# A change to a kernel

A Trainium2 kernel in Tile. Each change is traced through the code before it is run; then its result is given, and at the end why.

## The inputs

From the reference program:

~~~python
D_MODEL = 1024
BATCH = 1
SEQ = 1024
DEPTH = 1
CHUNK = 64
NORM_EPS = 1e-6
BRANCH_WIDTH = D_MODEL // 2
N_BRANCH = 3
GLA_HEADS = 4
GLA_DK = BRANCH_WIDTH // GLA_HEADS
GLA_DV = BRANCH_WIDTH // GLA_HEADS
GLA_RANK = 16
GLA_GATE_NORM = 16.0
S5_GROUP_CH = 16
S5_GROUPS = BRANCH_WIDTH // S5_GROUP_CH
S5_STATE = 64
S5_WIDTH = S5_GROUPS * S5_GROUP_CH
ML_HEADS = 4
ML_DH = BRANCH_WIDTH // ML_HEADS
ML_CONV = 4
D_FF = 2816
FFN_CONV = 3
GLA_QK = GLA_HEADS * GLA_DK
GLA_V = GLA_HEADS * GLA_DV
ML_W = ML_HEADS * ML_DH
IN_SPLITS = (GLA_QK, GLA_QK, GLA_V, GLA_RANK, GLA_V, S5_WIDTH,
             ML_W, ML_W, ML_W, ML_HEADS, ML_HEADS, ML_W, N_BRANCH * D_MODEL)
D_IN = sum(IN_SPLITS)
SPLIT_POINTS = tuple(int(v) for v in np.cumsum(IN_SPLITS)[:-1])
kernel_name = "hybrid_gla_s5_mlstm_convffn"
~~~

The reference program's inputs, by name, type and shape:

~~~text
x: float32 [1, 1024, 1024]
norm_mix_pre: float32 [1, 1024]
norm_mix_post: float32 [1, 1024]
norm_ffn_pre: float32 [1, 1024]
norm_ffn_post: float32 [1, 1024]
w_in: float32 [1, 1024, 7704]
gla_w_gk: float32 [1, 16, 512]
gla_b_gk: float32 [1, 512]
gla_norm: float32 [1, 128]
gla_w_proj: float32 [1, 512, 1024]
s5_a_re: float32 [1, 32, 64]
s5_a_im: float32 [1, 32, 64]
s5_log_dt: float32 [1, 32]
s5_b_re: float32 [1, 32, 64, 16]
s5_b_im: float32 [1, 32, 64, 16]
s5_c_re: float32 [1, 32, 16, 64]
s5_c_im: float32 [1, 32, 16, 64]
s5_d: float32 [1, 32, 16]
s5_w_glu: float32 [1, 512, 512]
s5_b_glu: float32 [1, 512]
s5_w_proj: float32 [1, 512, 1024]
ml_conv_w: float32 [1, 4, 1024]
ml_conv_b: float32 [1, 1024]
ml_b_i: float32 [1, 4]
ml_b_f: float32 [1, 4]
ml_w_proj: float32 [1, 512, 1024]
w_out: float32 [1, 1024, 1024]
ffn_w_up: float32 [1, 1024, 2816]
ffn_w_gate: float32 [1, 1024, 2816]
ffn_conv_w: float32 [1, 3, 2816]
ffn_conv_b: float32 [1, 2816]
ffn_w_down: float32 [1, 2816, 1024]
~~~

## The kernel

This version passes the check below. Parts that the changes do not touch are left out, as marked.

~~~python
import math
from contextlib import ExitStack
import concourse.bass as bass
import concourse.tile as tile
from concourse import mybir
from concourse._compat import with_exitstack
from concourse.masks import make_identity
F32 = mybir.dt.float32
F32R = mybir.dt.float32r
I32 = mybir.dt.int32
AF = mybir.ActivationFunctionType
ALU = mybir.AluOpType
AX = mybir.AxisListType
PSUM = bass.MemoryType.PSUM
DRAM = bass.MemoryType.DRAM
S = 1024
D = 1024
W = 512
RAW = 1
H = 4
DH = 128
DFF = 2816
NF = DFF // 128
EPS = 1e-6
C_Q, C_K, C_V, C_LR, C_R, C_SU = 0, 512, 1024, 1536, 1552, 2064
C_MQ, C_MK, C_MV, C_MI, C_MF, C_MO, C_G = 2576, 3088, 3600, 4112, 4116, 4120, 4632
@with_exitstack
def hybrid_layer(ctx: ExitStack, tc: tile.TileContext, a, out, dbg=None):
    nc = tc.nc
    pe, dve, act, pool, sync = nc.tensor, nc.vector, nc.scalar, nc.gpsimd, nc.sync
    const = ctx.enter_context(tc.tile_pool(name="const", bufs=1))
    wpool = ctx.enter_context(tc.tile_pool(name="w", bufs=2))
    small = ctx.enter_context(tc.tile_pool(name="small", bufs=4))
    ps2 = ctx.enter_context(tc.tile_pool(name="ps2", bufs=2, space=PSUM))
    ps1 = ctx.enter_context(tc.tile_pool(name="ps1", bufs=1, space=PSUM))
    dram = ctx.enter_context(tc.tile_pool(name="dram", bufs=1, space=DRAM))
    def big():
        return ps2.tile([128, 2, 512], F32, tag="z", name="z")
    def bank(shape):
        return ps1.tile(shape, F32, tag="m", name="m", bufs=3)
    def bank2(shape):
        return ps1.tile(shape, F32, tag="q", name="q", bufs=1)
    ident = const.tile([128, 128], F32, name="ident")
    make_identity(nc, ident)
    neghalf = const.tile([128, 8], F32, name="neghalf")
    pool.memset(neghalf, -0.5)
    pow_ins = []
    def rstd_of(ssq, n, width):
        r = small.tile([128, n], F32, tag="rstd", name="rstd")
        pool.tensor_scalar(r, ssq, 1.0 / width, EPS, op0=ALU.mult, op1=ALU.add)
        pow_ins.append(pool.tensor_tensor(r, r, neghalf[:, 0:n], op=ALU.pow))
        return r
    def after(first, then):
        tc.add_manual_dep(first.ins, then.ins.name,
                          mybir.DependencyInfo(mybir.DependencyClass.NoSync, mybir.DependencyReason.DATA),
                          reason="order")
    def split(hi, lo, src):
        act.copy(hi, src)
        dve.tensor_tensor(lo, src, hi.bitcast(F32), op=ALU.subtract)
    def load_w(srcs, rows, cols, step=0):
        raw = wpool.tile([128, rows, cols], F32, tag="raw", name="raw", bufs=RAW)
        hi = wpool.tile([128, rows, cols], F32R, tag="hi", name="hi")
        lo = wpool.tile([128, rows, cols], F32R, tag="lo", name="lo")
        for dst, src in srcs(raw):
            sync.dma_start(dst, src)
        for k in range(0, rows, step or rows):
            ks = slice(k, k + (step or rows))
            split(hi[:, ks, :], lo[:, ks, :], raw[:, ks, :])
        return hi, lo
    def col_tiles(w, cols):
        n = len(cols)
        return load_w(
            lambda raw: [
                (raw[:, :, i * 128:(i + 1) * 128],
                 w[:, c:c + 128].rearrange("(k p) c -> p k c", p=128))
                for i, c in enumerate(cols)
            ],
            w.shape[0] // 128, n * 128)
    def wide_tile(w, c0, n):
        return load_w(lambda raw: [(raw, w[:, c0:c0 + n].rearrange("(k p) c -> p k c", p=128))],
                      w.shape[0] // 128, n)
    def chan_major(wt, i, xh, xl, split_n=False):
        hi, lo = wt
        nk = hi.shape[1]
        ps = big()
        c = slice(i * 128, (i + 1) * 128)
        for ns in (((0,), (1,)) if split_n else ((0, 1),)):
            for k in range(nk):
                for p, (l, r) in enumerate(((hi, xh), (hi, xl), (lo, xh))):
                    for n in ns:
                        pe.matmul(ps[:, n, :], l[:, k, c], r(k, n),
                                  start=(k == 0 and p == 0), stop=(k == nk - 1 and p == 2))
        return ps
    def flat(ps):
        return ps.rearrange("p a b -> p (a b)")
    v_dram = [dram.tile([8, 128, W], F32, name=f"v{b}") for b in range(2)]
    su_dram = dram.tile([8, 128, W], F32, name="su")
    y_dram = [dram.tile([128, S], F32, name=f"y{j}") for j in range(4)]
    mg_dram = [dram.tile([128, S], F32, name=f"mg{j}") for j in range(8)]
    o_dram = [[dram.tile([128, S], F32, name=f"o{b}_{j}") for j in range(H)] for b in range(3)]
    x1_dram = [dram.tile([128, D], F32, name=f"x1_{i}") for i in range(8)]
    phase1 = ExitStack()
    up = phase1.enter_context(tc.tile_pool(name="u", bufs=1))
    uh = up.tile([128, 8, S], F32R, name="uh")
    ul = up.tile([128, 8, S], F32R, name="ul")
    evp = phase1.enter_context(tc.tile_pool(name="ev", bufs=2))
    s5p = phase1.enter_context(tc.tile_pool(name="s5", bufs=1))
    mc = phase1.enter_context(tc.tile_pool(name="mc", bufs=1))
    gp = phase1.enter_context(tc.tile_pool(name="g", bufs=14))
    def g(shape, dt=F32):
        return gp.tile(shape, dt, tag="g", name="g")
    def q4(shape):
        return s5p.tile(shape, F32, tag="q4", name="q4", bufs=9)
    def u_hi(k, n):
        return uh[:, k, n * 512:(n + 1) * 512]
    def u_lo(k, n):
        return ul[:, k, n * 512:(n + 1) * 512]
    w_in = a["w_in"][0]
    def transpose_split(src, hi_of, lo_of):
        for hf in range(2):
            ps = bank([128, 4, 128])
            for k in range(4):
                pe.transpose(ps[:, k, :], src[:, (hf * 4 + k) * 128:(hf * 4 + k + 1) * 128], ident)
            act.copy(hi_of(hf), ps)
            dve.tensor_tensor(lo_of(hf), ps, hi_of(hf).bitcast(F32), op=ALU.subtract)
    def tok_mm(wt, i, lhs, put, c0):
        hi, lo = wt
        ps = big()[:, 0, 0:hi.shape[2]]
        for k in range(8):
            for p, (l, r) in enumerate(((uh, hi), (ul, hi), (uh, lo))):
                pe.matmul(ps, lhs(l, k, i), r[:, k, :],
                          start=(k == 0 and p == 0), stop=(k == 7 and p == 2))
        put(i, c0, ps)
    def tok_lhs(l, k, i):
        return l[:, k, i * 128:(i + 1) * 128]
    def su_lhs(l, k, j):
        return l[:, k, j::8]
    def put_dram(dst):
        def put(i, c0, ps):
            n = min(ps.shape[1], W - c0)
            t = evp.tile([128, n], F32, tag="ev", name="ev")
            act.copy(t, ps[:, 0:n])
            sync.dma_start(dst[i, :, c0:c0 + n], t)
            if n < ps.shape[1]:
                act.copy(lif[:, i, :], ps[:, n:])
        return put
    lif = mc.tile([128, 8, 24], F32, name="lif")
    VN = 268
    def load_x(i):
        xt = g([128, D])
        for hf in range(2):
            c = slice(hf * 512, (hf + 1) * 512)
            sync.dma_start(xt[:, c], a["x"][0, i * 128:(i + 1) * 128, c])
        return xt
    ones = mc.tile([128, 128], F32, name="ones")
    pool.memset(ones, 1.0)
    grow = g([1, D])
    sync.dma_start(grow, a["norm_mix_pre"][0:1, :])
    xts = [load_x(0)]
    vw = [load_w(lambda raw: [(raw[:, k:k + 2, :],
                               w_in[k * 128:(k + 2) * 128, C_V:C_V + VN].rearrange("(k p) c -> p k c", p=128))
                              for k in range(0, 8, 2)], 8, VN, 2)]
    xts += [load_x(i) for i in range(1, 3)]
    gain = g([128, D])
    for hf in range(2):
        ps = bank([128, 512])
        pe.matmul(ps, ones[0:1, :], grow[:, hf * 512:(hf + 1) * 512], start=True, stop=True)
        act.copy(gain[:, hf * 512:(hf + 1) * 512], ps)
    for i in range(10):
        if i < 8:
            xt = xts[i]
            xn = g([128, D])
            ssq = small.tile([128, 1], F32, tag="ssq", name="ssq")
            act.activation(xn, xt, AF.Square, accum_out=ssq)
            r = rstd_of(ssq, 1, D)
            dve.scalar_tensor_tensor(out=xn, in0=xt, scalar=r[:, 0:1], in1=gain,
                                     op0=ALU.mult, op1=ALU.mult)
            t = slice(i * 128, (i + 1) * 128)
            transpose_split(xn, lambda hf: uh[:, hf * 4:hf * 4 + 4, t],
                            lambda hf: ul[:, hf * 4:hf * 4 + 4, t])
            if i + 3 < 8:
                xts.append(load_x(i + 3))
            if i == 0:
                vw.append(load_w(lambda raw: [
                    (raw[:, :, 0:260], w_in[:, C_V + VN:C_V + VN + 260].rearrange("(k p) c -> p k c", p=128)),
                    (raw[:, :, 260:268], w_in[:, C_MI:C_MI + 8].rearrange("(k p) c -> p k c", p=128))], 8, VN, 2))
            tok_mm(vw[0], i, tok_lhs, put_dram(v_dram[0]), 0)
        if i >= 2:
            tok_mm(vw[1], i - 2, tok_lhs, put_dram(v_dram[0]), VN)
    triu = mc.tile([128, 128], F32, name="triu")
    pool.affine_select(triu, ones, pattern=[[1, 128]], compare_op=ALU.is_ge, fill=0.0,
                       base=0, channel_multiplier=-1)
    sgn = mc.tile([128, 1], F32, name="sgn")
    pool.memset(sgn[0:64], 1.0)
    pool.memset(sgn[64:128], -1.0)
    sgnpi = mc.tile([128, 1], F32, name="sgnpi")
    twopi = 2.0 * math.pi * (1.0 - 2.0 ** -22)
    pool.memset(sgnpi[0:64], twopi)
    pool.memset(sgnpi[64:128], -twopi)
    rows = g([64, 128])
    pool.memset(rows, 0.0)
    sync.dma_start(rows[0:32], a["ml_conv_w"][0].rearrange("t (j p) -> (t j) p", p=128))
    sync.dma_start(rows[32:40], a["ml_conv_b"][0].rearrange("(j p) -> j p", p=128))
    sync.dma_start(rows[40:44], a["gla_b_gk"][0].rearrange("(j p) -> j p", p=128))
    sync.dma_start(rows[44:48], a["s5_b_glu"][0].rearrange("(j p) -> j p", p=128))
    sync.dma_start(rows[48:49], a["gla_norm"])
    ps = bank([128, 64])
    pe.transpose(ps, rows, ident[0:64, 0:64])
    cols = mc.tile([128, 64], F32, name="cols")
    dve.tensor_copy(cols, ps)
    ngk = mc.tile([128, 4], F32, name="ngk")
    dve.tensor_scalar(ngk, ps[:, 40:44], -1.0, None, op0=ALU.mult)
    half = mc.tile([128, 64], F32, name="half")
    dve.tensor_scalar(half, ps, 0.5, None, op0=ALU.mult)
    frow = g([88, 128])
    sync.dma_start(frow[0:66], a["ffn_conv_w"][0].rearrange("t (j p) -> (t j) p", p=128))
    sync.dma_start(frow[66:88], a["ffn_conv_b"][0].rearrange("(j p) -> j p", p=128))
    ps = bank([128, 88])
    pe.transpose(ps, frow, ident[0:88, 0:88])
    fcol = const.tile([128, 88], F32, name="fcol")
    dve.tensor_copy(fcol, ps)
    cmask = mc.tile([128, S], mybir.dt.bfloat16, name="cmask")
    pool.memset(cmask, 1.0)
    pool.memset(cmask.rearrange("p (c l) -> p c l", l=64)[:, :, 0:1], 0.0)
    pmask = g([128, 128])
    pool.tensor_copy(pmask, triu)
    pool.memset(pmask[0:64, 64:128], 0.0)
    imask = mc.tile([128, 1, 128], I32, name="imask")
    dve.tensor_copy(imask[:, 0, :], pmask)
    scz_t = g([128, 2, 4, 128])
    pool.memset(scz_t, 0.0)
    lrx = g([128, S], F32R)
    pool.memset(lrx.bitcast(F32), 0.0)
    for e in range(2):
        ps = bank([16, 4, 128])
        for q in range(4):
            pe.transpose(ps[:, q, :], lif[:, e * 4 + q, 0:16], ident)
        t = slice(e * 512, (e + 1) * 512)
        z = ps.rearrange("p a b -> p (a b)")
        act.copy(lrx[0:16, t], z)
        act.copy(lrx[64:80, t], z)
        dve.tensor_tensor(lrx[32:48, t], z, lrx[0:16, t].bitcast(F32), op=ALU.subtract)
    wgr = g([128, W])
    pool.memset(wgr, 0.0)
    for o in (0, 32, 64):
        sync.dma_start(wgr[o:o + 16, :], a["gla_w_gk"][0])
    wg = mc.tile([128, W], F32R, name="wg")
    wgl = g([128, W], F32R)
    split(wg, wgl, wgr)
    dve.tensor_copy(wg[64:96, :], wgl[64:96, :].bitcast(F32))
    def gla_gates(h):
        ps = big()
        for n in range(2):
            pe.matmul(ps[:, n, :], wg[:, h * 128:(h + 1) * 128], lrx[:, n * 512:(n + 1) * 512],
                      start=True, stop=True)
        z = flat(ps)
        bias = cols[:, 40 + h:41 + h]
        ax, mn, b = g([128, S]), g([128, S]), g([128, S])
        dve.tensor_scalar(mn, z, bias, 0.0, op0=ALU.add, op1=ALU.min)
        dve.scalar_tensor_tensor(out=ax, in0=mn, scalar=2.0, in1=z, op0=ALU.mult, op1=ALU.subtract)
        act.activation(ax, ax, AF.Exp, bias=ngk[:, h:h + 1])
        act.activation(ax, ax, AF.Ln, bias=1.0)
        dve.tensor_tensor(mn, mn, ax, op=ALU.subtract)
        dve.tensor_tensor_scan(b, cmask, mn, 0.0, op0=ALU.mult, op1=ALU.add)
        b3 = b.rearrange("p (c l) -> p c l", l=64)
        dve.tensor_tensor(mn.rearrange("p (c l) -> p c l", l=64),
                          b3[:, :, 63:64].to_broadcast([128, 16, 64]), b3, op=ALU.subtract)
        act.activation(ax, b, AF.Exp, scale=1.0 / 16)
        dec = small.tile([128, 16], F32, tag="dec", name="dec")
        act.copy(dec, ax[:, 63::64])
        act.activation(b, b, AF.Exp, scale=-1.0 / 16)
        act.activation(mn, mn, AF.Exp, scale=1.0 / 16)
        return ax, b, mn, dec
    def silu2(ps):
        t = g([128, S])
        act.activation(t, flat(ps), AF.Tanh, scale=0.5)
        dve.scalar_tensor_tensor(out=t, in0=t, scalar=1.0, in1=flat(ps), op0=ALU.add, op1=ALU.mult)
        return t
    def gla_inner(h, E, r2):
# ... lines 280 to 282 left out
        kt = g([128, 8, 128])
        for hf in range(2):
            ps = bank([128, 4, 128])
            for q in range(4):
                pr = hf * 4 + q
                pe.transpose(ps[:, q, :], kd[:, pr * 128:(pr + 1) * 128], ident)
            act.copy(kt[:, hf * 4:hf * 4 + 4, :], ps)
        for hf in range(2):
            ps = bank([128, 4, 128])
            for q in range(4):
                t = slice((hf * 4 + q) * 128, (hf * 4 + q + 1) * 128)
                pe.matmul(ps[:, q, :], ki[:, t], qd[:, t], start=True, stop=True)
            dve.copy_predicated(scz_t[:, hf], imask.to_broadcast([128, 4, 128]), ps)
        yield
        st = [g([128, 8, 128]) for _ in range(2)]
        pool.memset(st[0][:, 0, :], 0.0)
        for c in range(15):
# ... lines 300 to 302 left out
            pe.matmul(kv[:, c % 4, :], kt[p0:p0 + 64, pr, :], vt[p0:p0 + 64, pr, :],
                      start=True, stop=True)
            dve.scalar_tensor_tensor(
                out=st[(c + 1) // 8][:, (c + 1) % 8, :], in0=st[c // 8][:, c % 8, :],
                scalar=dec[:, c:c + 1], in1=kv[:, c % 4, :], op0=ALU.mult, op1=ALU.add)
        os_ = [g([128, 2, 4, 128]) for _ in range(2)]
        for hf in range(2):
            pa = bank([128, 4, 128])
            for q in range(4):
                pe.matmul(pa[:, q, :], scz_t[:, hf, q, :], vt[:, hf * 4 + q, :], start=True, stop=True)
            act.copy(os_[hf][:, 0], pa)
        yield
        yield
        for hf in range(2):
            oo, sq = os_[hf][:, 0], os_[hf][:, 1]
            pb = bank([128, 4, 128])
            for q in range(4):
                for e in range(2):
                    c = (hf * 4 + q) * 2 + e
                    pe.matmul(pb[e * 64:(e + 1) * 64, q, :], qd[:, c * 64:(c + 1) * 64],
                              st[c // 8][:, c % 8, :], start=True, stop=True)
            dve.tensor_tensor(oo, oo, pb, op=ALU.add)
            pool.tensor_tensor(sq, oo, oo, op=ALU.mult)
            ssq = small.tile([128, 4], F32, tag="ssq4", name="ssq4")
            dve.tensor_reduce(ssq, sq, axis=AX.X, op=ALU.add)
            rs = rstd_of(ssq, 4, DH)
            dve.tensor_tensor(oo, oo, rs.unsqueeze(2).to_broadcast([128, 4, 128]), op=ALU.mult)
        yield
        for hf in range(2):
            po = bank([128, 4, 128])
            for q in range(4):
                pe.transpose(po[:, q, :], os_[hf][:, 0, q, :], ident)
            t = slice(hf * 512, (hf + 1) * 512)
            dve.scalar_tensor_tensor(out=r2[0][:, t], in0=po.rearrange("p a b -> p (a b)"),
                                     scalar=half[:, 48:49], in1=r2[0][:, t], op0=ALU.mult, op1=ALU.mult)
        sync.dma_start(o_dram[0][h], r2[0])
    bi = mc.tile([128, 4], F32, name="bi")
    sync.dma_start(bi, a["ml_b_i"][0:1, :].broadcast_to([128, 4]))
    bf = mc.tile([128, 4], F32, name="bf")
    sync.dma_start(bf, a["ml_b_f"][0:1, :].broadcast_to([128, 4]))
    def mt(name, shape=(128, 4, 8)):
        return mc.tile(list(shape), F32, name=name)
    def f32c(t):
        return t.rearrange("p h j -> p (h j)")
    c_dram = dram.tile([32, 128], F32, name="c_dram")
    aa, s_in, enm, kwx, scx = mt("aa"), mt("s_in"), mt("enm"), mt("kwx"), mt("scx")
    kscale = 0.25 * DH ** -0.5
    def ml_gates():
        pack = g([128, 1032])
        free = [0]
        def mt(name, shape=(128, 4, 8)):
            n = math.prod(shape[1:])
            t = pack[0:shape[0], free[0]:free[0] + n]
            free[0] += n
            if len(shape) == 2:
                return t
            d = "abc"[:len(shape) - 1]
            return t.rearrange(f"p ({' '.join(d)}) -> p {' '.join(d)}", **{c: m for c, m in zip(d, shape[1:])})
        ig, xf, lf, e1 = mt("ig"), mt("xf"), mt("lf"), mt("e1")
        for dst, b_, o in ((ig, bi, 16), (xf, bf, 20)):
            dve.tensor_tensor(dst.rearrange("p h j -> p j h"), lif[:, :, o:o + 4],
                              b_.unsqueeze(1).to_broadcast([128, 8, 4]), op=ALU.add)
        dve.scalar_tensor_tensor(out=e1, in0=xf, scalar=-1.0, in1=xf, op0=ALU.mult, op1=ALU.max)
        act.activation(e1, e1, AF.Exp, scale=-1.0)
        act.activation(e1, e1, AF.Ln, bias=1.0)
        dve.tensor_scalar(lf, xf, 0.0, None, op0=ALU.min)
        dve.tensor_tensor(lf, lf, e1, op=ALU.subtract)
        yield
        ps = bank([128, 32])
        pe.matmul(ps, triu, f32c(lf), start=True, stop=True)
        bb = mt("bb")
        dve.tensor_copy(f32c(bb), ps)
        dve.tensor_tensor(aa, ig, bb, op=ALU.subtract)
        ps = bank([1, 32])
        pe.matmul(ps, ones[:, 0:1], f32c(lf), start=True, stop=True)
        blr = mt("blr", (1, 4, 8))
        dve.tensor_copy(f32c(blr), ps)
        yield
        ps = bank([32, 128])
        pe.transpose(ps, f32c(aa), ident)
        rowt = mt("rowt", (32, 3, 128))
        at, cm, ct = rowt[:, 0, :], rowt[:, 1, :], rowt[:, 2, :]
# ... lines 385 to 387 left out
        ps = bank([1, 32])
        pe.matmul(ps, cm[:, 127:128], ident[0:32, 0:32], start=True, stop=True)
        cmr = mt("cmr", (1, 4, 8))
        dve.tensor_copy(f32c(cmr), ps)
        d0 = mt("d0", (1, 4, 8))
        pool.memset(d0[:, :, 0:1], -3.0e38)
        dve.tensor_copy(d0[:, :, 1:8], blr[:, :, 0:7])
        dve.tensor_scalar(cmr[:, :, 0:1], cmr[:, :, 0:1], 0.0, None, op0=ALU.max)
        mcr = mt("mcr", (1, 2, 4, 8))
        dve.tensor_tensor_scan(f32c(mcr[:, 1]), f32c(d0), f32c(cmr), 0.0, op0=ALU.add, op1=ALU.max)
# ... lines 398 to 400 left out
        ps = bank([32, 1])
        pe.matmul(ps, f32c(mcr[:, 0]), ones[0:1, 0:1], start=True, stop=True)
        mcol = mt("mcol", (32, 1))
        dve.tensor_copy(mcol, ps)
        dve.tensor_scalar(ct, cm, mcol[:, 0:1], None, op0=ALU.max)
        sync.dma_start(c_dram, ct)
        ps = bank([128, 2, 32])
        pe.matmul(ps, ones[0:1, :], mcr.rearrange("p a h j -> p (a h j)"), start=True, stop=True)
        mb = mt("mb", (128, 2, 32))
        dve.tensor_copy(mb, ps)
        yield
        ps = bank([128, 32])
        pe.transpose(ps, ct, ident[0:32, 0:32])
        ctk = mt("ctk")
        dve.tensor_copy(f32c(ctk), ps)
        dve.tensor_tensor(f32c(s_in), mb[:, 0, :], f32c(ctk), op=ALU.subtract)
        act.activation(s_in, s_in, AF.Exp)
        dve.tensor_tensor(enm, bb, ctk, op=ALU.add)
        act.activation(enm, enm, AF.Exp, scale=-1.0)
        dve.tensor_tensor(f32c(kwx), f32c(aa), mb[:, 1, :], op=ALU.subtract)
        act.activation(kwx, kwx, AF.Exp)
        dve.tensor_scalar(kwx, kwx, kscale, None, op0=ALU.mult)
        dve.tensor_tensor(f32c(scx), mb[:, 0, :], mb[:, 1, :], op=ALU.subtract)
        act.activation(scx, scx, AF.Exp)
    def conv_silu2(ps, j):
        z = flat(ps)
        acc, t = g([128, S]), g([128, S])
        act.activation(acc, z, AF.Identity, scale=cols[:, 24 + j:25 + j], bias=cols[:, 32 + j:33 + j])
        for k in range(1, 4):
            dve.scalar_tensor_tensor(out=acc[:, k:], in0=z[:, 0:S - k],
                                     scalar=cols[:, (3 - k) * 8 + j:(3 - k) * 8 + j + 1],
                                     in1=acc[:, k:], op0=ALU.mult, op1=ALU.add)
        act.activation(t, acc, AF.Tanh, scale=0.5)
        dve.scalar_tensor_tensor(out=t, in0=t, scalar=1.0, in1=acc, op0=ALU.add, op1=ALU.mult)
        return t
    def ml_weights(h):
        wm = g([128, 8, 128])
        sync.dma_start(wm, c_dram[h * 8:(h + 1) * 8, :].unsqueeze(0).broadcast_to([128, 8, 128]))
        for j in range(8):
            act.activation(wm[:, j, :], wm[:, j, :], AF.Exp, scale=-1.0, bias=aa[:, h, j:j + 1])
        pool.affine_select(wm, wm, pattern=[[0, 8], [1, 128]], compare_op=ALU.is_ge, fill=0.0,
                           base=0, channel_multiplier=-1)
        return wm
    def ml_inner(h, wm, qm, km, tm):
# ... lines 445 to 455 left out
        for e in range(2):
            ps = bank([128, 4, 128])
            for q in range(4):
                t = slice((e * 4 + q) * 128, (e * 4 + q + 1) * 128)
                pe.matmul(ps[:, q, :], km[:, t], qm[:, t], start=True, stop=True)
            dve.scalar_tensor_tensor(out=wm[:, e * 4:e * 4 + 4, :], in0=ps, scalar=kscale,
                                     in1=wm[:, e * 4:e * 4 + 4, :], op0=ALU.mult, op1=ALU.mult)
# ... lines 463 to 465 left out
        for j in range(7):
            if j % 3 == 0:
                kv = bank([128, 3, 129])
            pe.matmul(kv[:, j % 3, :], kw[:, j, :], vx[:, j, :], start=True, stop=True)
            dve.scalar_tensor_tensor(out=st[:, j + 1, :], in0=st[:, j, :], scalar=scx[:, h, j:j + 1],
                                     in1=kv[:, j % 3, :], op0=ALU.mult, op1=ALU.add)
        yield
        nn = g([128, 8, 129])
        for j0, n in ((0, 3), (3, 3), (6, 2)):
            pa, pb = bank([128, 3, 129]), bank([128, 3, 129])
            for q in range(n):
                j = j0 + q
                pe.matmul(pb[:, q, :], qm[:, j * 128:(j + 1) * 128], st[:, j, :], start=True, stop=True)
                pe.matmul(pa[:, q, :], wm[:, j, :], vx[:, j, :], start=True, stop=True)
            dst = nn[:, j0:j0 + n, :]
            dve.tensor_tensor(dst, pb[:, 0:n, :],
                              s_in[:, h, j0:j0 + n].unsqueeze(2).to_broadcast([128, n, 129]), op=ALU.mult)
            dve.tensor_tensor(dst, dst, pa[:, 0:n, :], op=ALU.add)
        rd = small.tile([128, 8], F32, tag="rd", name="rd")
        dve.scalar_tensor_tensor(out=rd, in0=nn[:, :, 128], scalar=-1.0, in1=nn[:, :, 128],
                                 op0=ALU.mult, op1=ALU.max)
        dve.tensor_tensor(rd, rd, enm[:, h, :], op=ALU.max)
        dve.tensor_scalar(rd, rd, 2.0, None, op0=ALU.mult)
        dve.reciprocal(rd, rd)
        hd = g([128, 8, 128])
        dve.tensor_tensor(hd, nn[:, :, 0:128], rd.unsqueeze(2).to_broadcast([128, 8, 128]), op=ALU.mult)
        yield
        for e in range(2):
            po = bank([128, 4, 128])
            for q in range(4):
                pe.transpose(po[:, q, :], hd[:, e * 4 + q, :], ident)
            t = slice(e * 512, (e + 1) * 512)
            dve.scalar_tensor_tensor(out=tm[0][:, t], in0=tm[0][:, t], scalar=1.0,
                                     in1=po.rearrange("p a b -> p (a b)"), op0=ALU.add, op1=ALU.mult)
        sync.dma_start(o_dram[2][h], tm[0])
    def mul(o, x, y):
        pool.tensor_tensor(o, x, y, op=ALU.mult)
    def add(o, x, y):
        pool.tensor_tensor(o, x, y, op=ALU.add)
    def sub(o, x, y):
        pool.tensor_tensor(o, x, y, op=ALU.subtract)
    ptab = s5p.tile([128, 18, 32], F32, name="ptab")
    gtab = s5p.tile([128, 16, 32], F32, name="gtab")
    pr_t, pi_t = ptab[:, 0:9, :], ptab[:, 9:18, :]
    g_r, g_i = gtab[:, 0:8, :], gtab[:, 8:16, :]
    r8, t_hi, t_lo = (s5p.tile([128, 32], F32, name=n) for n in ("r8", "t_hi", "t_lo"))
    drow = s5p.tile([16, 32], F32, name="drow")
    iob = s5p.tile([128, 1, 128], F32, name="iob")
    magic = 1.5 * 2.0 ** 23
    def s5_base():
# ... lines 516 to 523 left out
        io = pool.iota(iob, pattern=[[0, 1], [1, 128]], base=0, channel_multiplier=0,
                  allow_small_or_imprecise_dtypes=True)
        after(last_a, io)
        ps = bank2([128, 2, 32])
        for i in range(2):
# ... lines 529 to 531 left out
        act.activation(ldt, ldt, AF.Exp)
        after(last_a, pool.tensor_tensor(mg, ldt, a_re, op=ALU.mult))
        act.activation(r8, mg, AF.Exp, scale=8.0)
        act.activation(mg, mg, AF.Exp)
# ... lines 536 to 539 left out
        dve.tensor_scalar(kk, th, 1.0 / (2.0 * math.pi), magic, op0=ALU.mult, op1=ALU.add)
        dve.tensor_scalar(kk, kk, -magic, None, op0=ALU.add)
        for c in (c1, c2, c3):
            dve.scalar_tensor_tensor(out=th, in0=kk, scalar=-c, in1=th, op0=ALU.mult, op1=ALU.add)
        dve.tensor_scalar(t1, th, 4.0 / math.pi, None, op0=ALU.mult)
        dve.tensor_scalar(kk, t1, magic, None, op0=ALU.add)
        dve.tensor_scalar(kk, kk, -magic, None, op0=ALU.add)
        sub(t1, t1, kk)
        fine = 1.5 * 2.0 ** 7
        dve.tensor_scalar(t_hi, t1, fine, None, op0=ALU.add)
        dve.tensor_scalar(t_hi, t_hi, -fine, None, op0=ALU.add)
        sub(t_lo, t1, t_hi)
        dve.tensor_scalar(th, th, 3.1415925, -3.1415925, op0=ALU.min, op1=ALU.max)
# ... lines 553 to 559 left out
        mul(pi_t[:, 1, :], mg, sn)
        dve.tensor_scalar(zr, pr_t[:, 1, :], -1.0, None, op0=ALU.add)
        mul(den, a_re, a_re)
        mul(t1, a_im, a_im)
# ... lines 564 to 574 left out
        def cmul(o_r, o_i, x_r, x_i, y_r, y_i, n):
            mul(o_r, x_r, y_r)
            mul(tp[:, 0:n, :], x_i, y_i)
            sub(o_r, o_r, tp[:, 0:n, :])
            mul(o_i, x_r, y_i)
            mul(tp[:, 0:n, :], x_i, y_r)
            add(o_i, o_i, tp[:, 0:n, :])
# ... lines 582 to 592 left out
    def s5_set(s):
        gs = slice(s * 4, s * 4 + 4)
        full = [128, 4, 8, 16]
        sq_ = [128, 4, 128]
        c0 = (s % 2) * 64
        def over_j(t):
            return t.unsqueeze(2).to_broadcast(full)
        def over_h(t):
            return t.rearrange("p n g -> p g n").unsqueeze(3).to_broadcast(full)
        bst = s5p.tile([128, 2, 4, 16], F32, tag="bst", name="bst", bufs=1)
        for i, nm, p0 in ((0, "s5_b_re", 0), (0, "s5_b_im", 64), (1, "s5_b_im", 0), (1, "s5_b_re", 64)):
            sync.dma_start(bst[p0:p0 + 64, i], a[nm][0, gs].rearrange("g p h -> p g h"))
        cl = s5p.tile([64, 3, 64], F32, tag="cl", name="cl", bufs=1)
# ... lines 606 to 615 left out
        ps = bank2([128, 2, 64])
        for i in range(2):
            pe.transpose(ps[:, i, :], cl[:, i:i + 2, :].rearrange("p a b -> p (a b)"), ident[0:64, 0:64])
        c01 = s5p.tile([128, 2, 4, 16], F32, tag="c01", name="c01", bufs=1)
        dve.tensor_scalar(c01[:, 0].rearrange("p g h -> p (g h)"), ps[:, 0, :], sgn[:, 0:1], None, op0=ALU.mult)
        dve.tensor_scalar(c01[:, 1].rearrange("p g h -> p (g h)"), ps[:, 1, :], -1.0, None, op0=ALU.mult)
        ca, tmp = q4(full), q4(full)
        pool.tensor_tensor(ca, over_j(c01[:, 0]), over_h(pr_t[:, 1:9, gs]), op=ALU.mult)
# ... lines 624 to 627 left out
        ps = bank2(sq_)
        for q in range(4):
            pe.transpose(ps[:, q, :], ba[:, q].rearrange("p j h -> p (j h)"), ident)
        act.copy(bv, ps)
        ps = bank2(sq_)
        for q in range(4):
            pe.transpose(ps[:, q, :], zr_[:, q].rearrange("p j h -> p (j h)"), ident)
        act.copy(ut, ps)
        kt = s5p.tile([16, 4, 15, 16], F32, tag="kt", name="kt", bufs=1)
        pool.memset(kt[:, :, 0:7, :], 0.0)
        ps = bank2([16, 4, 128])
        for q in range(4):
            pe.matmul(ps[:, q, 0:16], ba[:, q, 0, :], c01[:, 0, q, :], start=True, stop=True)
            pe.matmul(ps[:, q, 16:128], ba[:, q, 0, :],
                      ca[:, q, 0:7, :].rearrange("p n h -> p (n h)"), start=True, stop=True)
        act.copy(kt[:, :, 7:15, :], ps.rearrange("p q (n h) -> p q n h", h=16))
        dd = s5p.tile([16, 4, 16], F32, tag="dd", name="dd", bufs=1)
        pool.tensor_tensor(dd, ident[0:16, 0:16].unsqueeze(1).to_broadcast([16, 4, 16]),
# ... lines 646 to 653 left out
        for i in range(2):
            dve.tensor_scalar(pk, ph, magic, None, op0=ALU.add)
            dve.tensor_scalar(pk, pk, -magic, None, op0=ALU.add)
            sub(ph, ph, pk)
            if i == 0:
# ... lines 659 to 666 left out
        ps = bank2(sq_)
        for q in range(4):
            pe.matmul(ps[:, q, :], bv[:, q, :], ut[:, q, :], start=True, stop=True)
        act.copy(vv, ps)
        act.copy(ww[0:64], ps[64:128])
        act.copy(ww[64:128], ps[0:64])
        w1, w2, t1, xx = q4(sq_), q4(sq_), q4(sq_), q4([128, 4, 129])
        pool.memset(xx[:, :, 0:1], 0.0)
        def vtt(o, x, y, op):
            dve.tensor_tensor(o, x, y, op=op)
# ... lines 677 to 680 left out
        vtt(t1, vv, sn, ALU.mult)
        vtt(w2, w2, t1, ALU.subtract)
        for w, o in ((w1, vv), (w2, ww)):
            for q in range(4):
# ... lines 685 to 687 left out
        vtt(w1, vv, cs, ALU.mult)
        vtt(xx[:, :, 1:129], w1, t1, ALU.subtract)
        yield
        yield
        if s % 2 == 0:
            ysp.append(s5p.tile([128, 8, 128], F32, tag="ys", name="ys", bufs=1))
        ys = ysp[-1]
        dst = ys[:, :, c0:c0 + 64].rearrange("p j (g h) -> p g j h", h=16)
        ps = bank2(sq_)
        for q in range(4):
            pe.matmul(ps[:, q, :], ut[:, q, :], tt[:, q, :], start=True, stop=True)
        act.copy(dst, ps.rearrange("p q (j h) -> p q j h", h=16))
        ps = bank2(sq_)
        for q in range(4):
            pe.matmul(ps[:, q, :], xx[:, q, 0:128], ca[:, q].rearrange("p n h -> p (n h)"),
                      start=True, stop=True)
        dve.tensor_tensor(dst, dst, ps.rearrange("p q (j h) -> p q j h", h=16), op=ALU.add)
        if s % 2 == 0:
# ... lines 706 to 715 left out
    def s5_all():
        s5_base()
        yield
        for s in range(8):
            while s // 4 not in su_done:
                yield
            yield from s5_set(s)
            yield
    def glu():
        yh, yl = [], []
        for j in range(4):
            t, th_, tl = g([128, S]), g([128, S], F32R), g([128, S], F32R)
            sync.dma_start(t, y_dram[j])
            split(th_, tl, t)
            yh.append(th_)
            yl.append(tl)
        glu_w = wide_tile(a["s5_w_glu"][0], 0, 512)
        for j in range(4):
            ps = chan_major(glu_w, j, lambda k, n: yh[k][:, n * 512:(n + 1) * 512],
                            lambda k, n: yl[k][:, n * 512:(n + 1) * 512])
            t, y, o = g([128, S]), g([128, S]), g([128, S])
            sync.dma_start(y, y_dram[j])
# ... lines 738 to 743 left out
    def advance():
        for gen in list(running):
            try:
                next(gen)
            except StopIteration:
                running.remove(gen)
    def pump(n):
        for _ in range(n):
            advance()
    def su_half(hf, mid=None):
        wt = wide_tile(w_in, C_SU + hf * 256, 256)
        for i in range(8):
            tok_mm(wt, i, su_lhs, put_dram(su_dram), hf * 256)
            if i % 4 == 3:
                advance()
            if i == 1 and mid:
                mid()
        su_done.append(hf)
    su_done = []
    gates0 = []
    su_half(0, lambda: gates0.append(gla_gates(0)))
    E = gates0[0]
    running.append(ml_gates())
    running.append(s5_all())
    for h in range(H):
        wt = col_tiles(w_in, [C_K + h * 128, C_Q + h * 128])
        pk = flat(chan_major(wt, 0, u_hi, u_lo))
        advance()
# ... lines 772 to 775 left out
        dve.scalar_tensor_tensor(out=E[0], in0=pq, scalar=DH ** -0.5, in1=E[0], op0=ALU.mult, op1=ALU.mult)
        r2 = [None]
        running.append(gla_inner(h, E, r2))
        if h % 2 == 0:
            rw = col_tiles(w_in, [C_R + h * 128, C_R + (h + 1) * 128])
        E = gla_gates(h + 1) if h + 1 < H else None
        ps = chan_major(rw, h % 2, u_hi, u_lo)
        advance()
        r2[0] = silu2(ps)
    for hf in range(2):
        wt = wide_tile(w_in, C_MV + hf * 256, 256)
        for i in range(8):
            tok_mm(wt, i, tok_lhs, put_dram(v_dram[1]), hf * 256)
            if i % 4 == 3:
                advance()
    for h in range(H):
        wt = col_tiles(w_in, [C_MK + h * 128, C_MQ + h * 128])
        wm = ml_weights(h)
        ps = chan_major(wt, 0, u_hi, u_lo)
        advance()
        km = conv_silu2(ps, 4 + h)
        ps = chan_major(wt, 1, u_hi, u_lo)
        advance()
        qm = conv_silu2(ps, h)
        if h % 2 == 0:
            ow = col_tiles(w_in, [C_MO + h * 128, C_MO + (h + 1) * 128])
        ps = chan_major(ow, h % 2, u_hi, u_lo)
        advance()
        tm = g([128, S])
        act.activation(tm, flat(ps), AF.Tanh, scale=0.5)
        last = ml_inner(h, wm, qm, km, [tm])
        running.append(last)
    su_half(1)
    m_dram = dram.tile([8, 128, 7, 128], F32, name="m_dram")
    m7_dram = dram.tile([8, 128, 128], F32, name="m7_dram")
    pend = []
    def flush():
        while pend:
            pend.pop(0)()
    for bi_, b in enumerate((0, 2, 1)):
# ... lines 816 to 820 left out
        w_proj = a[("gla_w_proj", "s5_w_proj", "ml_w_proj")[b]][0]
        sc = 0.5 if b == 1 else 1.0
        oh, ol = [], []
        def load_o(b=b, sc=sc, oh=oh, ol=ol):
            for j in range(H):
                t, th_, tl = g([128, S]), g([128, S], F32R), g([128, S], F32R)
                sync.dma_start(t, o_dram[b][j])
                act.mul(th_, t, sc)
                dve.scalar_tensor_tensor(out=tl, in0=t, scalar=sc, in1=th_.bitcast(F32),
                                         op0=ALU.mult, op1=ALU.subtract)
                oh.append(th_)
                ol.append(tl)
        for jj in range(4):
            gw = wide_tile(w_in, C_G + b * D + jj * 256, 256)
            for e in range(2):
                j = jj * 2 + e
# ... lines 837 to 847 left out
                if e == 0:
                    pr = wpool.tile([128, 4, 256], F32, tag="raw", name="raw", bufs=RAW)
                    sync.dma_start(pr, w_proj[:, jj * 256:(jj + 1) * 256].rearrange("(k p) c -> p k c", p=128))
                    pw_ = (g([128, 4, 256], F32R), g([128, 4, 256], F32R))
                    split(pw_[0], pw_[1], pr)
                def ymm(j=j, e=e, t=t, pw_=pw_, oh=oh, ol=ol, bi_=bi_):
                    ps = chan_major(pw_, e, lambda k, n: oh[k][:, n * 512:(n + 1) * 512],
                                    lambda k, n: ol[k][:, n * 512:(n + 1) * 512])
                    advance()
                    dve.scalar_tensor_tensor(out=t, in0=t, scalar=1.0, in1=flat(ps), op0=ALU.add, op1=ALU.mult)
# ... lines 858 to 861 left out
                    if bi_ < 2:
                        sync.dma_start(mg_dram[j], t)
                    else:
                        md = m_dram[:, :, j, :] if j < 7 else m7_dram
                        sync.dma_start(md.rearrange("i p t -> p i t"),
                                       t.rearrange("p (i t) -> p i t", t=128))
                pend.append(ymm)
    flush()
    phase1.close()
    u2p = ctx.enter_context(tc.tile_pool(name="u2", bufs=1, reuse_waits="tile"))
    vh = u2p.tile([128, 8, S], F32R, name="vh")
    vl = u2p.tile([128, 8, S], F32R, name="vl")
    with tc.tile_pool(name="dt", bufs=2, reuse_waits="tile") as dt, tc.tile_pool(name="wo", bufs=1, reuse_waits="tile") as wop:
        gpost = wop.tile([128, D], F32, name="gpost")
        sync.dma_start(gpost, a["norm_mix_post"][0:1, :].broadcast_to([128, D]))
        gpre = wop.tile([128, D], F32, name="gpre")
        sync.dma_start(gpre, a["norm_ffn_pre"][0:1, :].broadcast_to([128, D]))
        wo = {}
        for nh in range(2):
            for kh in range(2):
                raw = wpool.tile([128, 4, 512], F32, tag="raw", name="raw", bufs=RAW)
                sync.dma_start(raw, a["w_out"][0, kh * 512:(kh + 1) * 512, nh * 512:(nh + 1) * 512]
                               .rearrange("(k p) c -> p k c", p=128))
                if nh == 0:
                    hi = wpool.tile([128, 4, 512], F32R, tag="hi", name="hi")
                    lo = wpool.tile([128, 4, 512], F32R, tag="lo", name="lo")
                else:
                    hi = wop.tile([128, 4, 512], F32R, name=f"woh{kh}")
                    lo = wop.tile([128, 4, 512], F32R, name=f"wol{kh}")
                for k in range(4):
                    split(hi[:, k, :], lo[:, k, :], raw[:, k, :])
                wo[nh, kh] = (hi, lo)
        for i in range(8):
            ts = slice(i * 128, (i + 1) * 128)
            mr = dt.tile([128, 8, 128], F32, tag="mr", name="mr")
            sync.dma_start(mr[:, 0:7, :], m_dram[i])
            sync.dma_start(mr[:, 7, :], m7_dram[i])
            mh = dt.tile([128, 8, 128], F32R, tag="mh", name="mh")
            ml = dt.tile([128, 8, 128], F32R, tag="ml", name="ml")
            for ks in (slice(0, 7), slice(7, 8)):
                act.mul(mh[:, ks, :], mr[:, ks, :], 0.5)
                dve.scalar_tensor_tensor(out=ml[:, ks, :], in0=mr[:, ks, :], scalar=0.5,
                                         in1=mh[:, ks, :].bitcast(F32), op0=ALU.mult, op1=ALU.subtract)
            ps = big()
            for nh in range(2):
                for k in range(8):
                    hi, lo = wo[nh, k // 4]
                    for p, (l, r) in enumerate(((mh, hi), (ml, hi), (mh, lo))):
                        pe.matmul(ps[:, nh, :], l[:, k, :], r[:, k % 4, :],
                                  start=(k == 0 and p == 0), stop=(k == 7 and p == 2))
            x1 = dt.tile([128, D], F32, tag="x1", name="x1")
            xr = dt.tile([128, D], F32, tag="xr", name="xr")
            sync.dma_start(xr, a["x"][0, ts, :])
            ssq = small.tile([128, 1], F32, tag="ssq", name="ssq")
            act.activation(x1, flat(ps), AF.Square, accum_out=ssq)
            r = rstd_of(ssq, 1, D)
            dve.scalar_tensor_tensor(out=x1, in0=flat(ps), scalar=r[:, 0:1], in1=gpost, op0=ALU.mult, op1=ALU.mult)
            dve.tensor_tensor(x1, x1, xr, op=ALU.add)
            sync.dma_start(x1_dram[i], x1)
            flush()
            def post(x1=x1, xr=xr, ts=ts):
                ssq = small.tile([128, 1], F32, tag="ssq", name="ssq")
                act.activation(xr, x1, AF.Square, accum_out=ssq)
                r = rstd_of(ssq, 1, D)
                dve.scalar_tensor_tensor(out=xr, in0=x1, scalar=r[:, 0:1], in1=gpre, op0=ALU.mult, op1=ALU.mult)
                transpose_split(xr, lambda hf: vh[:, hf * 4:hf * 4 + 4, ts],
                                lambda hf: vl[:, hf * 4:hf * 4 + 4, ts])
            pend.append(post)
        flush()
    def v_hi(k, n):
        return vh[:, k, n * 512:(n + 1) * 512]
    def v_lo(k, n):
        return vl[:, k, n * 512:(n + 1) * 512]
    acp = ctx.enter_context(tc.tile_pool(name="acc", bufs=1, reuse_waits="tile"))
    hp = ctx.enter_context(tc.tile_pool(name="h", bufs=4, reuse_waits="tile"))
    tp2 = ctx.enter_context(tc.tile_pool(name="ft", bufs=2, reuse_waits="tile"))
    acc = [acp.tile([128, D], F32, name=f"acc{i}") for i in range(8)]
    gfin = acp.tile([128, D], F32, name="gfin")
    sync.dma_start(gfin, a["norm_ffn_post"][0:1, :].broadcast_to([128, D]))
    w_up, w_gt, w_dn = a["ffn_w_up"][0], a["ffn_w_gate"][0], a["ffn_w_down"][0]
    def up_gate(f):
        fc = slice(f * 128, (f + 1) * 128)
        wt = load_w(lambda raw: [(raw[:, :, 0:128], w_up[:, fc].rearrange("(k p) c -> p k c", p=128)),
                                 (raw[:, :, 128:256], w_gt[:, fc].rearrange("(k p) c -> p k c", p=128))], 8, 256)
        z = flat(chan_major(wt, 0, v_hi, v_lo, split_n=(f == 0)))
        cv = tp2.tile([128, S], F32, tag="cv", name="cv")
# ... lines 948 to 954 left out
        hh = hp.tile([128, S], F32R, tag="hh", name="hh")
        hl = hp.tile([128, S], F32R, tag="hl", name="hl")
# ... lines 957 to 979 left out
    def finish(i):
        ssq = small.tile([128, 1], F32, tag="ssq", name="ssq")
        t = tp2.tile([128, D], F32, tag="cv", name="cv")
        act.activation(t, acc[i], AF.Square, accum_out=ssq)
        r = rstd_of(ssq, 1, D)
        x1 = tp2.tile([128, D], F32, tag="x1", name="x1")
        sync.dma_start(x1, x1_dram[i])
        for hf in range(2):
# ... lines 988 to 997 left out
_INS = ['x', 'norm_mix_pre', 'norm_mix_post', 'norm_ffn_pre', 'norm_ffn_post', 'w_in',
# ... lines 999 to 1003 left out
_OUTS = [((1, 1024, 1024), 'float32')]
def kernel(**inputs):
# ... lines 1006 to 1012 left out
    for name in _INS:
        a = _np.ascontiguousarray(inputs[name])
        arrays[f"in_{name}_dram"] = a
        args[name] = nc.dram_tensor(f"in_{name}_dram", a.shape, _mybir.dt.from_np(a.dtype), kind="ExternalInput").ap()
    outs = []
    for i, (shape, dtype) in enumerate(_OUTS):
        dt = _mybir.dt.from_np(_np.dtype(dtype))
        outs.append(nc.dram_tensor(f"out_{i}_dram", shape, dt, kind="ExternalOutput").ap())
# ... lines 1021 to 1025 left out
~~~

## The check

Each version is built for the chip and then run in the instruction-level simulator with its race detector on. The run must end, and the outputs must be finite and agree with the reference within bounds. A version can fail by a data race, a semaphore race, a deadlock, NaN or inf, wrong values, a read of memory that it has not written, or a refusal by the build. The simulator fills memory that was never written with NaN and refuses most reads of bytes that still belong to an earlier tile. Tile gives a tile its slot at its first write; tiles of one tag take their slots in the order in which the code first writes them, while other ready work may be reordered; a deadlock over slots is found when the kernel is built. The race detector takes semaphore waits and drains, with what follows from them, as order. Queue order serves between TensorE's matmuls and transposes, except in the row-tile case below; on another engine it does not order a compute instruction's write after an earlier compute instruction's read, whatever the distance. It also counts as data races, when nothing orders them, two engines on one PSUM bank and 32-partition quadrant, reads included; two matmuls from different row tiles of one tiling mode into one bank and quadrant; and two Pool instructions in which different Q7 cores both read or both write the same 16 partitions, the cores being counted from each operand's start partition. A wait on an engine's compute instruction covers its earlier compute instructions. Most reads of SBUF or PSUM bytes last written under another tensor's name are refused, padding included.

## Change 1, to the kernel above

~~~diff
--- before.py
+++ after.py
@@ -54,18 +54,27 @@
         tc.add_manual_dep(first.ins, then.ins.name,
                           mybir.DependencyInfo(mybir.DependencyClass.NoSync, mybir.DependencyReason.DATA),
                           reason="order")
+    chain = [False]
+    tail = {}
+    def ordered(eng, ins):
+        if chain[0]:
+            if eng in tail:
+                after(tail[eng], ins)
+            tail[eng] = ins
+        return ins
     def split(hi, lo, src):
-        act.copy(hi, src)
-        dve.tensor_tensor(lo, src, hi.bitcast(F32), op=ALU.subtract)
-    def load_w(srcs, rows, cols, step=0):
+        ordered("act", act.copy(hi, src))
+        ordered("dve", dve.tensor_tensor(lo, src, hi.bitcast(F32), op=ALU.subtract))
+    def load_w(srcs, rows, cols, late=None):
         raw = wpool.tile([128, rows, cols], F32, tag="raw", name="raw", bufs=RAW)
         hi = wpool.tile([128, rows, cols], F32R, tag="hi", name="hi")
         lo = wpool.tile([128, rows, cols], F32R, tag="lo", name="lo")
         for dst, src in srcs(raw):
             sync.dma_start(dst, src)
-        for k in range(0, rows, step or rows):
-            ks = slice(k, k + (step or rows))
-            split(hi[:, ks, :], lo[:, ks, :], raw[:, ks, :])
+        if late is None:
+            split(hi, lo, raw)
+        else:
+            late.append((hi, lo, raw))
         return hi, lo
     def col_tiles(w, cols):
         n = len(cols)
@@ -121,8 +130,7 @@
             ps = bank([128, 4, 128])
             for k in range(4):
                 pe.transpose(ps[:, k, :], src[:, (hf * 4 + k) * 128:(hf * 4 + k + 1) * 128], ident)
-            act.copy(hi_of(hf), ps)
-            dve.tensor_tensor(lo_of(hf), ps, hi_of(hf).bitcast(F32), op=ALU.subtract)
+            split(hi_of(hf), lo_of(hf), ps)
     def tok_mm(wt, i, lhs, put, c0):
         hi, lo = wt
         ps = big()[:, 0, 0:hi.shape[2]]
@@ -139,10 +147,10 @@
         def put(i, c0, ps):
             n = min(ps.shape[1], W - c0)
             t = evp.tile([128, n], F32, tag="ev", name="ev")
-            act.copy(t, ps[:, 0:n])
+            ordered("act", act.copy(t, ps[:, 0:n]))
             sync.dma_start(dst[i, :, c0:c0 + n], t)
             if n < ps.shape[1]:
-                act.copy(lif[:, i, :], ps[:, n:])
+                ordered("act", act.copy(lif[:, i, :], ps[:, n:]))
         return put
     lif = mc.tile([128, 8, 24], F32, name="lif")
     VN = 268
@@ -157,36 +165,53 @@
     grow = g([1, D])
     sync.dma_start(grow, a["norm_mix_pre"][0:1, :])
     xts = [load_x(0)]
+    late = []
     vw = [load_w(lambda raw: [(raw[:, k:k + 2, :],
                                w_in[k * 128:(k + 2) * 128, C_V:C_V + VN].rearrange("(k p) c -> p k c", p=128))
-                              for k in range(0, 8, 2)], 8, VN, 2)]
-    xts += [load_x(i) for i in range(1, 3)]
+                              for k in range(0, 8, 2)], 8, VN, late)]
+    xts += [load_x(i) for i in range(1, 4)]
     gain = g([128, D])
     for hf in range(2):
         ps = bank([128, 512])
         pe.matmul(ps, ones[0:1, :], grow[:, hf * 512:(hf + 1) * 512], start=True, stop=True)
         act.copy(gain[:, hf * 512:(hf + 1) * 512], ps)
+    xns = []
+    def norm(i):
+        if 0 < i < 5:
+            xts.append(load_x(i + 3))
+        xn = g([128, D])
+        ssq = small.tile([128, 1], F32, tag="ssq", name="ssq")
+        ordered("act", act.activation(xn, xts[i], AF.Square, accum_out=ssq))
+        r = rstd_of(ssq, 1, D)
+        ordered("dve", dve.scalar_tensor_tensor(out=xn, in0=xts[i], scalar=r[:, 0:1], in1=gain,
+                                                op0=ALU.mult, op1=ALU.mult))
+        xns.append(xn)
+    def chunks(w, ks):
+        hi, lo, raw = w
+        for k in ks:
+            split(hi[:, k:k + 2, :], lo[:, k:k + 2, :], raw[:, k:k + 2, :])
+    chain[0] = True
+    norm(0)
+    chunks(late[0], (0,))
     for i in range(10):
         if i < 8:
-            xt = xts[i]
-            xn = g([128, D])
-            ssq = small.tile([128, 1], F32, tag="ssq", name="ssq")
-            act.activation(xn, xt, AF.Square, accum_out=ssq)
-            r = rstd_of(ssq, 1, D)
-            dve.scalar_tensor_tensor(out=xn, in0=xt, scalar=r[:, 0:1], in1=gain,
-                                     op0=ALU.mult, op1=ALU.mult)
             t = slice(i * 128, (i + 1) * 128)
-            transpose_split(xn, lambda hf: uh[:, hf * 4:hf * 4 + 4, t],
+            if i > 0 and i + 1 < 8:
+                norm(i + 1)
+            transpose_split(xns[i], lambda hf: uh[:, hf * 4:hf * 4 + 4, t],
                             lambda hf: ul[:, hf * 4:hf * 4 + 4, t])
-            if i + 3 < 8:
-                xts.append(load_x(i + 3))
             if i == 0:
+                chunks(late[0], (2, 4, 6))
                 vw.append(load_w(lambda raw: [
                     (raw[:, :, 0:260], w_in[:, C_V + VN:C_V + VN + 260].rearrange("(k p) c -> p k c", p=128)),
-                    (raw[:, :, 260:268], w_in[:, C_MI:C_MI + 8].rearrange("(k p) c -> p k c", p=128))], 8, VN, 2))
+                    (raw[:, :, 260:268], w_in[:, C_MI:C_MI + 8].rearrange("(k p) c -> p k c", p=128))], 8, VN, late))
+                norm(1)
+            if i in (1, 2):
+                chunks(late[1], (i * 4 - 4, i * 4 - 2))
             tok_mm(vw[0], i, tok_lhs, put_dram(v_dram[0]), 0)
         if i >= 2:
             tok_mm(vw[1], i - 2, tok_lhs, put_dram(v_dram[0]), VN)
+    chain[0] = False
     triu = mc.tile([128, 128], F32, name="triu")
     pool.affine_select(triu, ones, pattern=[[1, 128]], compare_op=ALU.is_ge, fill=0.0,
                        base=0, channel_multiplier=-1)
~~~

### Trace

1. Hunks in order.
 - Helpers: `chain`, `tail` and `ordered` add an edge `after(tail[eng], ins)` per engine. `split` passes its ACT copy and DVE subtract through it. `load_w` swaps `step` for `late`.
 - `transpose_split`: its copy and subtract become one `split(hi_of(hf), lo_of(hf), ps)` on a tag `m` bank.
 - `put_dram`: the two ACT copies are wrapped (tag `ev`, tile `lif`).
 - Head of phase 1: `late`, four x loads instead of three (tag `g`, 14 slots), functions `norm` and `chunks`, and a reordered ten-trip loop (tags `raw`, `hi`, `lo`, `ssq`, `rstd`, `g`). The chain is on only there.

2. Are all rows of `vw[0]` split before `tok_mm` reads them? `load_w(..., 8, VN, late)` appends `(hi, lo, raw)` as `late[0]`. `chunks(late[0], (0,))` writes rows 0:2, and in trip 0 `chunks(late[0], (2, 4, 6))` writes rows 2:8. Both precede `tok_mm(vw[0], 0, ...)`, which reads k = 0..7. The four DMAs, `for k in range(0, 8, 2)`, fill raw rows 0:8. Every byte has a writer under its own name.

3. The same for `vw[1]`. It is made in trip 0, so `late[1]` exists at trip 1. `chunks(late[1], (i * 4 - 4, i * 4 - 2))` gives (0, 2) at i=1 and (4, 6) at i=2, which is rows 0:8. Its first reader is `tok_mm(vw[1], i - 2, ...)` at i=2, later in the same trip. Its raw columns are 0:260 and 260:268, all 268. Complete.

4. Does `raw` with `bufs=RAW`, which is 1, jam now that splits are late? The second raw tile is first written after `chunks(late[0], (2, 4, 6))` in the code, so every reader of the first raw tile already stands before it. Those readers need only the raw DMAs and, through the chain, norm(0), chunk 0 and the transposes of `xns[0]`; none needs the second raw tile. The next raw user, in `su_half(0, ...)`, comes after the loop, when `late[1]` has been consumed. `hi` and `lo` have two slots for two live tiles. Python's `late` list keeps references, but a release goes by the accessors traced.

5. Indices in `norm`. Before the loop `xts` holds x0..x3. norm(1) appends x4, norm(2) x5, norm(3) x6, norm(4) x7; `0 < i < 5` stops there. norm(0) runs before the loop, norm(1) in trip 0, and norm(i+1) in trips 1 to 6, so norm(7) is in trip 6; trip 7 is excluded by `i + 1 < 8`. `xns` is appended in order, so `xns[i]` exists at each trip: trip 0 has xn0, trip 4 has xn0..xn5, trip 7 has xn0..xn7. `pow_ins` still gets its entries in tile order.

6. Slots of tag `g`. First writes in code order: grow, x0, x1, x2, x3, gain, xn0, x4, xn1, x5, xn2, x6, xn3, x7 (fourteen), xn4, xn5, xn6, xn7. The fifteenth, xn4, needs one release. grow's last reader is the second gain matmul, long before; x0 ends at norm(0)'s DVE op. At trip 3 in code order the live tiles are gain, x4..x7, xn3 and xn4: seven of fourteen. No starvation.

7. Can the chain edges together with slots form a cycle? Each edge goes from an earlier traced instruction to a later one on the same engine, ACT or DVE. Data edges also run forward in code order. For slots, take the earliest unissued instruction: everything before it is done, later tiles of its tag cannot have taken a slot ahead of it, and it needs only that the live count in code order fits.
 - `m`: three banks; each transpose bank ends at its `split`.
 - `z`: two slots; each ends at `put`.
 - `ev`: two slots, each ending at its store.
 - `ssq` and `rstd`: four slots, each ending at the norm's DVE op.
 So some instruction can always proceed. Hardware queues receive the sorted order, in which waits point only backward.

8. Is the edge's direction right? `after(first, then)` calls `tc.add_manual_dep(first.ins, then.ins.name, ...)` and `ordered` passes `after(tail[eng], ins)`, old one first. Were the edge to mean that `first` waits for `then`, the Square of norm(0) would wait, through the chain, on the copy of its own transposes, a cycle. The helper is named and used as `after(last_a, io)`, with the reason "order", and the API's arguments run from one instruction to another. The printed uses fit the forward reading, though they do not prove it, since neither direction closes a visible loop there. This stays a residual doubt.

9. Could a NoSync edge displace a needed wait? Chain neighbours on ACT: Square(xn1) then the copy into uh; copy of `t` then copy of `lif`, both reading one `ps`; hi chunk then next hi chunk, disjoint rows. On DVE: ul halves at different k ranges, lo chunks of different rows, xn products. None of these neighbours writes bytes that the next one reads or overwrites. The real dependences, Square to DVE on xn, Pool's `r` to DVE, ACT's hi to DVE's lo, cross engines and get their waits from tracking.

10. New or moved operands. `split(hi_of(hf), lo_of(hf), ps)` issues the same ACT copy and the same DVE subtract, with a PSUM bank as its only PSUM input; the Trainium skill's PSUM page allows one PSUM tensor input to a VectorE instruction, and `hi.bitcast(F32)` lies in SBUF. The lambdas use `t`, assigned before `norm(i + 1)`, whose locals do not rebind it, and they are called at once. Both engines reading a bank, ACT then DVE, remain ordered because the DVE op reads what ACT wrote. Pool ops are those of `rstd_of`, unchanged.

11. Do the wrapped calls return something with `.ins`? The passing code uses `.ins` on results of `pool.tensor_tensor` and `pool.iota`; `act.copy`, `act.activation` with `accum_out` and the DVE ops go through the same kind of builder. No printed line makes them differ.

12. Leftovers. Both callers that passed `step` now pass `late`; `col_tiles`, `wide_tile` and `up_gate`'s printed call take the default and split whole, as without a step before. `chain[0] = False` precedes `triu`, so later `transpose_split`, `put_dram` and `split` calls add no edges. No tile is added and no pool resized, so space is unchanged. Lines left out in `s5_base` and `finish` do not decide any of this.

13. Weighing. No fault was followed to a failure. The riskiest new element is the forced ACT and DVE order with a single `raw` slot; it closes because `chunks(late[0], (2, 4, 6))` stands ahead of the second `load_w`, and every edge runs forward in code order. The remaining doubt is the edge direction of step 8, which would give a cycle at build. The forecast is a pass.

Verdict before the run: it passes the check (chance of passing: 87 in 100).

### Result

The version deadlocked.

~~~text
DeadlockException: Deadlock detected!
Tile kt_2122 (needed by I-2123, InstMemset from kernel.py::662) is waiting for a slot of tag 'kt' (without tag= or offset=, a tile's tag is its name) of pool 's5' (bufs=1); all of that tag's slots are held by kt_1474.
Tile raw_191 (needed by I-194, InstDMACopy from kernel.py::73) is waiting for a slot of tag 'raw' (without tag= or offset=, a tile's tag is its name) of pool 'w' (bufs=1); all of that tag's slots are held by raw_139.
Tile dd_2134 (needed by I-2135, InstTensorTensor from kernel.py::670) is waiting for a slot of tag 'dd' (without tag= or offset=, a tile's tag is its name) of pool 's5' (bufs=1); all of that tag's slots are held by dd_1486.
Tile bst_1964 (needed by I-1965, InstDMACopy from kernel.py::629) is waiting for a slot of tag 'bst' (without tag= or offset=, a tile's tag is its name) of pool 's5' (bufs=1); all of that tag's slots are held by bst_1352.
Tile cl_2769 (needed by I-2770, InstDMACopy from kernel.py::632) is waiting for a slot of tag 'cl' (without tag= or offset=, a tile's tag is its name) of pool 's5' (bufs=1); all of that tag's slots are held by cl_1969.
If the tiles on a line above must be live at the same time, raise bufs= for their tag or give some of them another tag.
  line 1046, in kernel: with _tile.TileContext(nc) as tc:
~~~

## Trying a fix

Step 8's residual doubt is likely the fault: `after(tail[eng], ins)` makes the old instruction wait for the new one. The chunk splits of raw_139 then never issue, and raw_191 (line 73, `bufs=1`) finds no slot. The kt, dd, bst and cl lines are likely consequences. `ordered` needs its edge reversed.

~~~diff
--- before.py
+++ after.py
@@ -60,5 +60,5 @@
         if chain[0]:
             if eng in tail:
-                after(tail[eng], ins)
+                after(ins, tail[eng])
             tail[eng] = ins
         return ins
~~~

The edge now starts at the new instruction and names the old one, so Square of norm(0) waits for nothing later, and raw_139 is released after its four chunks. Every chain edge agrees with code order; tags `g`, `m`, `z` and `ev` fit by steps 6 and 7. The older `after(last_a, ...)` calls stay as they passed, since `last_a` is set in left-out lines. The remaining risks are a hidden slot cycle or a wait lost to a NoSync edge. Chance of passing: 86 in 100.

The patched version passed the check.

The pass confirms that reversing the chain's edge suffices for this check; it was not run on a chip. It does not show that each of the chain's edges is needed. The patch cures the fault for the check and keeps all of change 1. The helper `after(first, then)` still takes its arguments against their names, so the printed calls `after(last_a, io)` and the one on the `mg` product are places to check; whether they need mending turns on `last_a`, which is set in left-out lines.

## Why change 1 failed

The first argument of `tc.add_manual_dep` waits for the instruction that the second one names. The rule comes from the two results together: with `after(tail[eng], ins)` the build deadlocks, and with only those arguments swapped the version passes.

The cycle that step 8 describes exists whatever the slot counts, which is why no `bufs` had to be raised.

Before the change no chain ran over these lines. Their data dependences, the slots and the scheduler's own choice ordered them, and the printed calls of `after` evidently closed no cycle, since that kernel builds.

On a chip. The build stops while the instructions are being ordered, so no program exists and nothing reaches a chip.

The trace in hindsight. Step 8 asked the right question and worked out the right cycle, then closed it on the argument names and on `after(last_a, io)` being a use of the helper. It admitted that those uses prove nothing, yet step 13 still ranked the change a pass. A dependent instruction may well record the name of the one it waits for: `first.ins, then.ins.name` hands over an instruction object and a name, which fits the first recording the second as its dependency. That hint was in the printed helper and was not weighed.

Step 7's "Each edge goes from an earlier traced instruction to a later one" took the waits to run forward in code order, and step 4's release of `raw` rests on that. Neither holds for this version; with the patched version's swap the waits do run that way. Step 7's "So some instruction can always proceed" and step 13's "it closes", with "every edge runs forward in code order", fail for the same reason. Step 7 also ends `ssq` at the norm's DVE op; its last reader is the Pool `tensor_scalar` in `rstd_of`. Step 9 names a wrong neighbour: on ACT the Square into xn1 is followed by trip 0's copy of `t`, and it is the later Squares, from `norm(2)` on, that stand before a copy into `uh`; its conclusion does not depend on this. The fourteen slots of step 6 recount correctly.

To carry over. When a change puts an existing dependency helper to heavy use, settle which argument waits for which before judging the edges. A helper that closed no cycle in one or two calls proves nothing about a chain of calls over data-dependent instructions.
